# Reordering the norm work at the seam between the first feed-forward block and the mixer, with new square and add numbering

A Trainium2 kernel in raw Bass, reviewed for correctness before it was run.

## The reference

~~~python
import jax, jax.numpy as jnp
from jax import lax
import numpy as np
D_MODEL = 1024
BATCH = 1
SEQ = 1024
DEPTH = 1
DEC_BATCH = 8
DEC_SEQ = 4
PAST_LEN = 8192
PAGE_SIZE = 128
D_MIX = D_MODEL
D_CONV = D_MIX // 2
D_LRU = D_MIX - D_CONV
CONV_GROUPS = 8
LRU_HEADS = 8
LRU_HEAD_DIM = D_LRU // LRU_HEADS
CONV_WIDTH = 31
LRU_CONV_WIDTH = 4
LRU_C = 8.0
D_FF = 2816
D_PLE = 256
D_IN = 2 * D_CONV + 2 * D_LRU
EPS = 1e-6
FFN_RES_WEIGHT = 0.5
kernel_name = "hymba_conformer_rglru_macaron_step"
def rmsnorm(x, g):
    xf = x.astype(jnp.float32)
    y = xf * lax.rsqrt(jnp.mean(xf * xf, axis=-1, keepdims=True) + EPS)
    return (y * g.astype(jnp.float32)).astype(x.dtype)
def swiglu_ffn(x, w_gu, w_down):
    gu = x @ w_gu
    gate, up = jnp.split(gu, 2, axis=-1)
    return (jax.nn.silu(gate) * up) @ w_down
def causal_dwconv(xp, w, b):
    c = xp.shape[-1]
    y = lax.conv_general_dilated(xp, w[:, None, :].astype(xp.dtype), window_strides=(1,),
                                 padding='VALID', dimension_numbers=('NWC', 'WIO', 'NWC'),
                                 feature_group_count=c)
    return y + b
def lru_combine(left, right):
    a_l, b_l = left
    a_r, b_r = right
    return a_l * a_r, a_r * b_l + b_r
def mixer_block(x, conv_buf, lconv_buf, h0, pre_g, post_g, w_in, conv_w, conv_b, conv_norm_g,
                lru_conv_w, lru_conv_b, lru_wa, lru_ba, lru_wx, lru_bx, lru_lambda, w_out):
    bsz, t, _ = x.shape
    h = rmsnorm(x, pre_g)
    u = h @ w_in
    u_val, u_glu, u_x, u_gelu = jnp.split(u, [D_CONV, 2 * D_CONV, 2 * D_CONV + D_LRU], axis=-1)
    g = u_val * jax.nn.sigmoid(u_glu)
    gp = jnp.concatenate([conv_buf.astype(g.dtype), g], axis=1)
    c = causal_dwconv(gp, conv_w, conv_b)
    c = jax.nn.silu(rmsnorm(c, conv_norm_g))
    new_conv_buf = gp[:, -(CONV_WIDTH - 1):, :]
    xp = jnp.concatenate([lconv_buf.astype(u_x.dtype), u_x], axis=1)
    xc = causal_dwconv(xp, lru_conv_w, lru_conv_b)
    new_lconv_buf = xp[:, -(LRU_CONV_WIDTH - 1):, :]
    xh = xc.reshape(bsz, t, LRU_HEADS, LRU_HEAD_DIM)
    r = jax.nn.sigmoid(jnp.einsum('bthi,hij->bthj', xh, lru_wa).reshape(bsz, t, D_LRU) + lru_ba)
    i_g = jax.nn.sigmoid(jnp.einsum('bthi,hij->bthj', xh, lru_wx).reshape(bsz, t, D_LRU) + lru_bx)
    log_a = -LRU_C * r.astype(jnp.float32) * jax.nn.softplus(-lru_lambda.astype(jnp.float32))
    a = jnp.exp(log_a)
    bterm = jnp.sqrt(-jnp.expm1(2.0 * log_a)) * (i_g * xc).astype(jnp.float32)
    bterm = bterm.at[:, 0, :].add(a[:, 0, :] * h0.astype(jnp.float32))
    _, hs = lax.associative_scan(lru_combine, (a, bterm), axis=1)
    h_last = hs[:, -1, :].astype(h0.dtype)
    yb = hs.astype(x.dtype) * jax.nn.gelu(u_gelu)
    out = jnp.concatenate([c, yb], axis=-1) @ w_out
    return x + rmsnorm(out, post_g), new_conv_buf, new_lconv_buf, h_last
def decoder_layer(x, p, conv_buf, lconv_buf, h0, l,
                  ffn1_pre_g, ffn1_post_g, ffn1_w_gu, ffn1_w_down,
                  mix_pre_g, mix_post_g, w_in, conv_w, conv_b, conv_norm_g,
                  lru_conv_w, lru_conv_b, lru_wa, lru_ba, lru_wx, lru_bx, lru_lambda, w_out,
                  ffn2_pre_g, ffn2_post_g, ffn2_w_gu, ffn2_w_down,
                  ple_norm_g, ple_w_gate, ple_w_proj, ple_post_g):
    x = x + FFN_RES_WEIGHT * rmsnorm(swiglu_ffn(rmsnorm(x, ffn1_pre_g[l]), ffn1_w_gu[l], ffn1_w_down[l]),
                                     ffn1_post_g[l])
    x, cb, lcb, hl = mixer_block(x, conv_buf, lconv_buf, h0, mix_pre_g[l], mix_post_g[l], w_in[l],
                                 conv_w[l], conv_b[l], conv_norm_g[l], lru_conv_w[l], lru_conv_b[l],
                                 lru_wa[l], lru_ba[l], lru_wx[l], lru_bx[l], lru_lambda[l], w_out[l])
    x = x + FFN_RES_WEIGHT * rmsnorm(swiglu_ffn(rmsnorm(x, ffn2_pre_g[l]), ffn2_w_gu[l], ffn2_w_down[l]),
                                     ffn2_post_g[l])
    gate = jax.nn.sigmoid(rmsnorm(x, ple_norm_g[l]) @ ple_w_gate[l])
    e = p @ ple_w_proj[l]
    x = x + rmsnorm(gate * e, ple_post_g[l])
    return x, cb, lcb, hl
def setup_inputs(seed: int = 0) -> dict:
    key = jax.random.key(seed)
    ks = iter(jax.random.split(key, 40))
    f32 = jnp.float32
    def nrm(shape, scale):
        return jax.random.normal(next(ks), shape, f32) * scale
    def gain(shape):
        return 1.0 + 0.05 * jax.random.normal(next(ks), shape, f32)
    x_prompt = nrm((BATCH, SEQ, D_MODEL), 1.0)
    x_sample = nrm((DEC_BATCH, DEC_SEQ, D_MODEL), 1.0)
    cache_conv = nrm((DEPTH, DEC_BATCH, CONV_WIDTH - 1, D_CONV), 0.5)
    state_lru_conv = nrm((DEPTH, DEC_BATCH, LRU_CONV_WIDTH - 1, D_LRU), 0.5)
    state_lru_h = nrm((DEPTH, DEC_BATCH, D_LRU), 0.5)
    p_prompt = nrm((DEPTH, BATCH, SEQ, D_PLE), 1.0)
    p_sample = nrm((DEPTH, DEC_BATCH, DEC_SEQ, D_PLE), 1.0)
    u = jax.random.uniform(next(ks), (DEPTH, D_LRU), f32, minval=0.9, maxval=0.999)
    a0 = u ** (1.0 / LRU_C)
    lru_lambda = jnp.log(a0) - jnp.log1p(-a0)
    return {
        "x_prompt": x_prompt, "x_sample": x_sample,
        "cache_conv": cache_conv, "state_lru_conv": state_lru_conv, "state_lru_h": state_lru_h,
        "p_prompt": p_prompt, "p_sample": p_sample,
        "ffn1_pre_g": gain((DEPTH, D_MODEL)), "ffn1_post_g": gain((DEPTH, D_MODEL)),
        "ffn1_w_gu": nrm((DEPTH, D_MODEL, 2 * D_FF), D_MODEL ** -0.5),
        "ffn1_w_down": nrm((DEPTH, D_FF, D_MODEL), D_FF ** -0.5),
        "mix_pre_g": gain((DEPTH, D_MODEL)), "mix_post_g": gain((DEPTH, D_MODEL)),
        "w_in": nrm((DEPTH, D_MODEL, D_IN), D_MODEL ** -0.5),
        "conv_w": nrm((DEPTH, CONV_WIDTH, D_CONV), CONV_WIDTH ** -0.5),
        "conv_b": nrm((DEPTH, D_CONV), 0.01),
        "conv_norm_g": gain((DEPTH, D_CONV)),
        "lru_conv_w": nrm((DEPTH, LRU_CONV_WIDTH, D_LRU), LRU_CONV_WIDTH ** -0.5),
        "lru_conv_b": nrm((DEPTH, D_LRU), 0.01),
        "lru_wa": nrm((DEPTH, LRU_HEADS, LRU_HEAD_DIM, LRU_HEAD_DIM), LRU_HEAD_DIM ** -0.5),
        "lru_ba": nrm((DEPTH, D_LRU), 0.01),
        "lru_wx": nrm((DEPTH, LRU_HEADS, LRU_HEAD_DIM, LRU_HEAD_DIM), LRU_HEAD_DIM ** -0.5),
        "lru_bx": nrm((DEPTH, D_LRU), 0.01),
        "lru_lambda": lru_lambda,
        "w_out": nrm((DEPTH, D_MIX, D_MODEL), D_MIX ** -0.5),
        "ffn2_pre_g": gain((DEPTH, D_MODEL)), "ffn2_post_g": gain((DEPTH, D_MODEL)),
        "ffn2_w_gu": nrm((DEPTH, D_MODEL, 2 * D_FF), D_MODEL ** -0.5),
        "ffn2_w_down": nrm((DEPTH, D_FF, D_MODEL), D_FF ** -0.5),
        "ple_norm_g": gain((DEPTH, D_MODEL)),
        "ple_w_gate": nrm((DEPTH, D_MODEL, D_MODEL), D_MODEL ** -0.5),
        "ple_w_proj": nrm((DEPTH, D_PLE, D_MODEL), D_PLE ** -0.5),
        "ple_post_g": gain((DEPTH, D_MODEL)),
    }
def reference(x_prompt, x_sample, cache_conv, state_lru_conv, state_lru_h, p_prompt, p_sample,
              ffn1_pre_g, ffn1_post_g, ffn1_w_gu, ffn1_w_down,
              mix_pre_g, mix_post_g, w_in, conv_w, conv_b, conv_norm_g,
              lru_conv_w, lru_conv_b, lru_wa, lru_ba, lru_wx, lru_bx, lru_lambda, w_out,
              ffn2_pre_g, ffn2_post_g, ffn2_w_gu, ffn2_w_down,
              ple_norm_g, ple_w_gate, ple_w_proj, ple_post_g):
    dt = x_prompt.dtype
    xp, xs = x_prompt, x_sample
    conv_p, lconv_p, h_p = [], [], []
    conv_s, lconv_s, h_s = [], [], []
    for l in range(DEPTH):
        zc = jnp.zeros((BATCH, CONV_WIDTH - 1, D_CONV), dt)
        zl = jnp.zeros((BATCH, LRU_CONV_WIDTH - 1, D_LRU), dt)
        zh = jnp.zeros((BATCH, D_LRU), state_lru_h.dtype)
        xp, cb, lcb, hl = decoder_layer(
            xp, p_prompt[l], zc, zl, zh, l,
            ffn1_pre_g, ffn1_post_g, ffn1_w_gu, ffn1_w_down,
            mix_pre_g, mix_post_g, w_in, conv_w, conv_b, conv_norm_g,
            lru_conv_w, lru_conv_b, lru_wa, lru_ba, lru_wx, lru_bx, lru_lambda, w_out,
            ffn2_pre_g, ffn2_post_g, ffn2_w_gu, ffn2_w_down,
            ple_norm_g, ple_w_gate, ple_w_proj, ple_post_g)
        conv_p.append(cb); lconv_p.append(lcb); h_p.append(hl)
        xs, cb, lcb, hl = decoder_layer(
            xs, p_sample[l], cache_conv[l], state_lru_conv[l], state_lru_h[l], l,
            ffn1_pre_g, ffn1_post_g, ffn1_w_gu, ffn1_w_down,
            mix_pre_g, mix_post_g, w_in, conv_w, conv_b, conv_norm_g,
            lru_conv_w, lru_conv_b, lru_wa, lru_ba, lru_wx, lru_bx, lru_lambda, w_out,
            ffn2_pre_g, ffn2_post_g, ffn2_w_gu, ffn2_w_down,
            ple_norm_g, ple_w_gate, ple_w_proj, ple_post_g)
        conv_s.append(cb); lconv_s.append(lcb); h_s.append(hl)
    new_conv_p = jnp.stack(conv_p)
    new_lru_conv_p = jnp.stack(lconv_p)
    new_lru_h_p = jnp.stack(h_p)
    new_conv_s = jnp.stack(conv_s)
    new_lru_conv_s = jnp.stack(lconv_s)
    new_lru_h_s = jnp.stack(h_s)
    return (xp, xs, new_conv_p, new_lru_conv_p, new_lru_h_p, new_conv_s, new_lru_conv_s, new_lru_h_s)
_drawn_inputs = setup_inputs
def setup_inputs(seed=0):
    import zlib
    import numpy as np
    out = dict(_drawn_inputs(seed))
    spreads = {}
    factors = {'conv_b': 5.181,
     'lru_ba': 21.346,
     'lru_bx': 8.0,
     'ffn2_pre_g': 2.842,
     'ffn2_post_g': 4.067,
     'ple_norm_g': 19.666,
     'ple_post_g': 2.958}
    for name, (base, spread) in spreads.items():
        noise = np.random.default_rng([zlib.crc32(name.encode()), seed]).standard_normal(out[name].shape)
        drawn = base * np.exp(spread * noise) if base else spread * noise
        out[name] = __import__('jax').numpy.asarray(drawn.astype(out[name].dtype))
    for name, factor in factors.items():
        out[name] = (out[name] * factor).astype(out[name].dtype)
    return out
~~~

## The kernel before

This version passed the check below.

Parts that the change does not touch are left out, as marked.

~~~python
from contextlib import ExitStack
import concourse.bass as bass
from concourse import mybir
F32 = mybir.dt.float32
F32R = mybir.dt.float32r
ALU = mybir.AluOpType
ACT = mybir.ActivationFunctionType
P = 128
D = 1024
KT = D // P
FF = 2816
NJ = 4
PLE = 256
PT = PLE // P
SEQ, NB, DEC = 1024, 8, 4
TOK = SEQ + NB * DEC
NC = 3
C = TOK // NC
LAST = SEQ - 2 * C
CW, LW = 31, 4
CH, LH = CW - 1, LW - 1
BLK = 32
NBLK = 2 * NB + 1 + SEQ // BLK
NOUT = NBLK - 1
CG = 8
CSLOT = BLK // CG
EPS = 1e-6
G = 2
NI = FF // P // G
WIDE = 256
HALF = KT * WIDE // 2
PAIRS = KT // 2
SQ = 3
BANKS = 6
STEP = NC * (2 * G + KT)
VECTORS = [("ffn1_pre_g", 8), ("ffn1_post_g", 8), ("mix_pre_g", 8), ("mix_post_g", 8),
# ... lines 37 to 39 left out
ROW = {}
for _name, _n in VECTORS:
    ROW[_name] = sum(n for _, n in VECTORS[:len(ROW)])
NROWS = sum(n for _, n in VECTORS)
OUT_UNITS = ((0, 1, 2, 3), (2, 3, 4, 5), (4, 5, 6, 7))
def out_tiles(c):
    return [2 * (n % 4) + t for n in OUT_UNITS[c] for t in range(2)]
PLE_SEQ = [(c, n) for c in range(NC) for n in OUT_UNITS[c]]
def ring_plan():
# ... lines 49 to 89 left out
    put_ple(*PLE_SEQ[0], (0,))
    for c, (u, t) in enumerate(((0, 1), (1, 0), (1, 1))):
        for k in range(PT):
            put("pT", c, k)
# ... lines 94 to 108 left out
        for h in range(6):
            put("y", c, h)
    return at, n
NORMS = ([("pre1", c, KT) for c in range(NC)]
         + [(n, c, KT) for c in range(NC) for n in ("post1", "pre2")]
         + [("conv", c, NJ) for c in range(NC)]
         + [(n, c, KT) for c in range(NC) for n in ("post2", "pre3")]
         + [(n, c, KT) for c in range(NC) for n in ("post3", "pre4")]
         + [("post4", c, KT) for c in range(NC)])
NORM = {(n, c): i for i, (n, c, _) in enumerate(NORMS)}
TILES = [t for _, _, t in NORMS]
BEHIND = [i for i, (n, _, _) in enumerate(NORMS) if not n.startswith("pre")]
SQ0 = [sum(TILES[:i]) for i in range(len(TILES) + 1)]
ADD0 = [sum(t - 1 for t in TILES[:i]) for i in range(len(TILES) + 1)]
CHAIN = list(range(len(NORMS)))
CHAIN[NORM["pre3", 0]], CHAIN[NORM["post2", 1]] = NORM["post2", 1], NORM["pre3", 0]
POS = {i: n for n, i in enumerate(CHAIN)}
PAIR_SLOTS = ((0, 1), (2, 3, 4), (5, 6, 7), (8, 9, 10), (11, 12, 13), (14, 15))
def aux_plan():
    at, n = {}, 0
    first = NORM["conv", 0]
    def norm(i):
        nonlocal n
        at["norm", i] = n
        n += 1
        if i < NORM["post4", 1]:
            at["spread", i] = n
            n += 1
    for i in CHAIN[:first]:
        norm(i)
    for p, slots in enumerate(PAIR_SLOTS):
        for t in slots:
            at["conv", t] = n
            n += 1
        for x in (2 * p, 2 * p + 1):
            for which in "ri":
                at[which, x] = n
                n += 1
    for i in CHAIN[first:]:
        norm(i)
    return at
RING, RING_N = ring_plan()
AUX = aux_plan()
WIDE0 = {"ffn1": 0, "mix": 2 * NI, "ffn2": 2 * NI + 16, "ple": 4 * NI + 16}
N_WIDE = WIDE0["ple"] + 8
# ... lines 154 to 161 left out
EARLY = 5
# ... lines 163 to 178 left out
def build(nc, a, out):
    ctx = ExitStack()
    with ctx:
# ... lines 182 to 276 left out
        toep_dram = nc.dram_tensor("toeplitz", (NJ * P, 2, BLK, BLK), F32, kind="Internal").ap()
        ps = ctx.enter_context(nc.psum_tensor("ps", [P, BANKS, 512], F32))
        ps_aux = ctx.enter_context(nc.psum_tensor("ps_aux", [P, 2, 512], F32))
        def f32(t):
            return t.bitcast(F32)
        def oc_tile(c, m, n=1):
            return oc[:, m:m + n, :] if c == 0 else acc[:, m:m + n, cols(c - 1)]
        def acc_tile(c, m, n=1):
            return acc[:, m:m + n, cols(c)]
        def piece(i):
# ... lines 287 to 312 left out
        def sem(name):
            return ctx.enter_context(nc.semaphore(name))
# ... lines 315 to 388 left out
        IN_UNITS = [0, 2, 1, 3, 4, 5, 6, 7]
# ... lines 390 to 446 left out
        FIRST = NORM["conv", 0]
        GATED = 2 * FIRST
        LAST_GATED = AUX["i", 11] + 1 - GATED
# ... lines 450 to 455 left out
        def _(sp_eng):
# ... lines 457 to 535 left out
            eng.wait_ge(states_out, 64)
            eng.wait_ge(x_lo_done, 3 * PAIRS + PAIRS)
            ffn_loads(1)
            load_down(2 * NI, a["ple_w_proj"][0].rearrange("(t p) n -> p t n", p=P))
# ... lines 540 to 561 left out
        def _(eng):
# ... lines 563 to 589 left out
            def zero_blocks(j, n):
# ... lines 591 to 593 left out
                load_cache(j)
            def inverse_root(name, c):
                i = NORM[name, c]
                if POS[i] > 1:
                    eng.wait_ge(aux_full, AUX["spread", CHAIN[POS[i] - 2]] + 1)
                eng.wait_ge(mean_done, POS[i] + 1)
                eng.tensor_tensor(inverse(i), std[:, 8:11], std[:, 12:15], ALU.pow
                                  ).then_inc(root_done, 1)
            for c in range(NC):
                inverse_root("pre1", c)
            inverse_root("post1", 0)
            inverse_root("pre2", 0)
            inverse_root("post1", 1)
            eng.wait_ge(psum_full, RING["ffn", 0] + NI * STEP)
            zero_blocks(0, 0)
            zero_blocks(1, 1)
            inverse_root("pre2", 1)
            inverse_root("post1", 2)
            inverse_root("pre2", 2)
            eng.wait_ge(x_lo_done, 3 * PAIRS)
            eng.wait_ge(sq_done, SQ0[NORM["pre2", 2] + 1])
            eng.memset(toep_first[:, :, :, :], 0.0).then_inc(toep_zero, 1)
            eng.wait_ge(gw_lo_done, 1)
            eng.memset(toep_mid[:, :, :, :], 0.0).then_inc(toep_zero, 1)
            store_states(0)
            store_states(1)
            eng.wait_ge(conv_out[0], 16 * 12)
            eng.wait_ge(aux_full, AUX["conv", CSLOT - 1] + 1)
            load_cache(2)
            eng.wait_ge(gt_done, 6)
            zero_blocks(3, 2)
            store_states(2)
            store_states(3)
            for i in CHAIN[FIRST:]:
                inverse_root(*NORMS[i][:2])
        @block.tensor
        def _(eng):
            def bank(n, ncols=C):
                if n >= BANKS:
                    eng.wait_ge(psum_free, n - BANKS + 1)
# ... lines 634 to 640 left out
            def wide(s, k, t):
                sl = slice(k * WIDE + t * P, k * WIDE + t * P + P)
                return w_hi[s][:, sl], w_lo[s][:, sl]
            def tile_product(dst, s, t, c, mid=None, xs=(x_hi, x_lo)):
                for k in range(KT):
                    wh, wl = wide(s, k, t)
                    mm = passes(dst, wh, wl, xs[0][:, k, cols(c)], xs[1][:, k, cols(c)],
                                k == 0, k == KT - 1)
                    if k == KT - 1:
                        mm.then_inc(psum_full, 1)
                    if mid:
                        mid(k)
            def start_products(c, ts, mid=None):
                dsts = [bank(RING["first", c, t]) for t in ts]
                for k in range(KT):
                    if c == 0 and k % 4 == 0 and ts[0] != 3:
                        eng.wait_ge(wide_lo, ts[0] + k // 4 + 1)
                    eng.wait_ge(psum_free, RING["xT", c, k] + 1)
                    for dst, t in zip(dsts, ts):
                        wh, wl = wide(t // 2, k, t % 2)
                        mm = passes(dst, wh, wl, x_hi[:, k, cols(c)], x_lo[:, k, cols(c)],
                                    k == 0, k == KT - 1)
                        if k == KT - 1:
                            mm.then_inc(psum_full, 1)
                    if mid:
                        mid(k)
            def norm_sum(name, c):
                i = NORM[name, c]
                n = AUX["norm", i]
                eng.wait_ge(add_done, ADD0[i + 1])
                if i == FIRST:
                    eng.wait_ge(aux_free, LAST_GATED - 1)
                elif i > 0:
                    eng.wait_ge(mean_done, POS[i])
                if i == NORM["post4", 2]:
                    eng.wait_ge(spread_out, POS[NORM["post4", 0]] + 1)
                scale = ones[:, 0:1] if TILES[i] == KT else ones[:, 1:2]
                for q in range(3):
                    t0 = min(P * q, C - P)
                    mm = eng.matmul(ps_aux[:, n % 2, q:q + 1], ssum[:, i % 2, t0:t0 + P],
                                    scale, start=True, stop=True)
                mm.then_inc(aux_full, 1)
            def norm_spread(name, c):
                i = NORM[name, c]
                n = AUX["spread", i]
                eng.wait_ge(root_done, POS[i] + 1)
                if i == FIRST:
                    eng.wait_ge(aux_free, LAST_GATED)
                elif i > 0:
                    eng.wait_ge(spread_out, POS[i])
                for q in range(3):
# ... lines 692 to 696 left out
            def down_products(f, i, c, ms=range(KT), mid=None):
                Q = NI * NC * G * f
# ... lines 699 to 710 left out
            SPECS = [(0, 0), (0, 1), (1, 0), (1, 1)]
            def gate_products(f, i, c, mid=None, ts=range(4)):
                for t in ts:
                    s, h = SPECS[t]
# ... lines 715 to 723 left out
            def ffn_step(f, i):
# ... lines 725 to 727 left out
                for c in range(NC):
                    down_products(f, i, c)
            def ffn_first(f, x0, mid):
                for c in range(NC):
                    eng.wait_ge(x_lo_done, x0 + PAIRS * (c + 1))
                    gate_products(f, 0, c, mid=mid)
                    if c == 1:
# ... lines 735 to 738 left out
                down_products(f, 0, 2)
            def ffn_last(f, post, pre):
                i = NI - 1
                def in_gates(c, t, k):
# ... lines 743 to 776 left out
            features(0, range(4))
            eng.wait_ge(rows_in, 16 * (len(VECTORS) + 3))
            dst = bank(RING["params"], 512)
            eng.transpose(dst[:, 0:NROWS], rows[0:NROWS, 0:P], ident[0:NROWS, 0:NROWS])
# ... lines 781 to 787 left out
            for c in range(NC):
                def first_sums(k):
                    if k == 4:
                        norm_sum("pre1", c)
                    if k == 6:
                        norm_spread("pre1", c)
                def third(k):
                    if k in (2, 5):
# ... lines 796 to 806 left out
            with eng.Fori(1, NI - 1) as i:
                ffn_step(0, i)
            ffn_last(0, "post1", "pre2")
            def vg_group(c, ns, mid=None):
                dsts = [bank(RING["vg", c, n]) for n in ns]
                for k in range(KT):
                    if k % 2 == 0:
                        eng.wait_ge(x_lo_done, PAIRS * c + k // 2 + 1)
                    for dst, n in zip(dsts, ns):
                        wh, wl = wide(n // 2, k, n % 2)
                        mm = passes(dst, wh, wl, x_hi[:, k, cols(c)], x_lo[:, k, cols(c)],
                                    k == 0, k == KT - 1)
                        if k == KT - 1:
                            mm.then_inc(psum_full, 1)
                    if mid:
                        mid(k)
            def second_norms(k):
                if k == 6:
                    norm_sum("pre2", 1)
                if k == 7:
                    norm_spread("pre2", 1)
                    norm_sum("post1", 2)
                    norm_spread("post1", 2)
            def third_norms(k):
                if k == 4:
                    norm_sum("pre2", 2)
            eng.wait_ge(wide_lo, 2 * (WIDE0["mix"] + 1))
            eng.wait_ge(x_lo_done, PAIRS)
            for n in range(4):
                if n == 2:
                    eng.wait_ge(wide_lo, 2 * (WIDE0["mix"] + 2))
                tile_product(bank(RING["vg", 0, n]), n // 2, n % 2, 0)
            vg_group(1, (0, 1, 2, 3), second_norms)
            vg_group(2, (0, 1))
            vg_group(2, (2, 3), third_norms)
            def lru_gates(x):
                j, c, t = lru_tile(x)
                for g, which in enumerate("ri"):
                    n = AUX[which, x]
                    eng.wait_ge(aux_free, aux_gated(n - 2))
                    passes(ps_aux[:, n % 2, 0:C], gw_hi[:, g, j, :], gw_lo[:, g, j, :],
                           xc_hi[:, x % 2, :], xc_lo[:, x % 2, :], True, True
                           ).then_inc(aux_full, 1)
            def in_unit(u, behind=None, mid=None):
                eng.wait_ge(wide_lo, 2 * (WIDE0["mix"] + u + 1))
                for c in range(NC):
                    for t in range(2):
                        tile_product(bank(RING["in", u, c, t]), u % 2, t, c,
                                     mid and (lambda k: mid(c, t, k)))
                        if behind:
                            behind(2 * c + t)
            def conv_slot(t):
                j, s = divmod(t, CSLOT)
                n = AUX["conv", t]
                if t == 0:
                    eng.wait_ge(mean_done, FIRST)
                elif t == 1:
                    eng.wait_ge(spread_out, FIRST)
                else:
# ... lines 866 to 930 left out
            for c in range(NC):
                for n in OUT_UNITS[c]:
                    out_unit(c, n)
            def first_norms(c, t, k):
                if (c, t, k) == (1, 0, 0):
                    norm_sum("pre3", 1)
# ... lines 937 to 950 left out
            def p_features(c, k):
                if k in (2, 5):
                    eng.wait_ge(p_read, 16 * 10)
                    to_features(lambda i: p_in[:, i, :], RING["pT", c, k // 4], c, k // 4)
            def ple_gates(c, n, mid=None, ts=(0, 1)):
                v = WIDE0["ple"] + n
                eng.wait_ge(wide_lo, 2 * (v + 1))
                if n == OUT_UNITS[c][0]:
                    eng.wait_ge(x_lo_done, 6 * PAIRS + PAIRS * (c + 1))
                for t in ts:
                    tile_product(bank(RING["ple", c, n % 4, t]), v % 2, t, c,
                                 mid and (lambda k: mid(t, k)))
            def ple_proj(c, n):
                q = n % 4
                for t in range(2):
# ... lines 966 to 970 left out
                    mm.then_inc(psum_full, 1)
            def ple_unit(s, mid=None):
                ple_gates(*PLE_SEQ[s], mid)
                ple_proj(*PLE_SEQ[s])
# ... lines 975 to 1037 left out
        def _(eng):
            own = [0]
            def done(ins):
                own[0] += 1
                ins.then_inc(act_own, 1)
                eng.wait_ge(act_own, own[0])
            def split_half(v, h, s=None, gain=None, last_use=None):
                if s is None:
                    s, gain = v % 2, wide_gain(v)
                if last_use is None and v >= 2:
                    last_use = wide_last_use(v - 2)
                if last_use is not None and h == 0:
                    eng.wait_ge(psum_full, last_use)
                eng.wait_ge(raw_in[h], v * 16 + 16)
                if gain is None:
                    sl = slice(h * HALF, (h + 1) * HALF)
                    eng.activation(w_hi[s][:, sl], raw[:, sl], ACT.Copy).then_inc(wide_hi, 1)
                    return
                for k in range(4 * h, 4 * h + 4):
                    sl = slice(k * WIDE, (k + 1) * WIDE)
                    ins = eng.activation(w_hi[s][:, sl], raw[:, sl], ACT.Copy, scale=vec(gain, k))
                ins.then_inc(wide_hi, 1)
            def split_wide(v):
                for h in range(2):
                    split_half(v, h)
            def split_down(d, last_use=None):
                if last_use is not None:
                    eng.wait_ge(psum_full, last_use)
                eng.wait_ge(rawd_in, d * 16 + 16)
                eng.activation(wd_hi[:, :], rawd[:, :], ACT.Copy).then_inc(down_hi, 1)
            def square(i, m, src, src_sem=None, count=None, offset=0.0):
                if src_sem is not None:
                    eng.wait_ge(src_sem, count)
                if m == 0:
                    if i > 1:
                        eng.wait_ge(aux_full, AUX["norm", i - 2] + 1)
                    dst = ssum[:, i % 2, :]
                else:
                    n = ADD0[i] + m - 1
                    if n >= SQ:
                        eng.wait_ge(add_done, n - SQ + 1)
                    dst = sq[:, n % SQ, :]
                eng.activation(dst, src, ACT.Square, bias=offset).then_inc(sq_done, 1)
            def mean(name, c):
                i = NORM[name, c]
                n = AUX["norm", i]
                eng.wait_ge(aux_full, n + 1)
                if i > 0:
                    eng.wait_ge(root_done, POS[i])
                eng.activation(std[:, 8:11], ps_aux[:, n % 2, 0:3], ACT.Identity, bias=eps_t[:, :]
                               ).then_inc(mean_done, 1)
            def spread(name, c):
                i = NORM[name, c]
                n = AUX["spread", i]
                eng.wait_ge(aux_full, n + 1)
                eng.activation(rstd_tile(i), ps_aux[:, n % 2, 0:C], ACT.Copy).then_inc(spread_out, 1)
            def squares(name, c, src, sem_, count0):
                i = NORM[name, c]
                for m in range(TILES[i]):
                    square(i, m, src(m), sem_, count0 + m + 1)
            def apply_pair(name, c, x0, src, q):
                i = NORM[name, c]
                eng.wait_ge(x_new, x0 + PAIRS * c + q + 1)
                eng.activation(x_hi[:, 2 * q:2 * q + 2, cols(c)], src(c, 2 * q, 2), ACT.Copy
                               ).then_inc(x_hi_done, 1)
                for m in (2 * q, 2 * q + 1):
                    square(i, m, src(c, m)[:, 0, :])
            def silu(f, i, c, h):
                R, Q = RING["ffn", f], NI * NC * G * f
# ... lines 1107 to 1111 left out
            def hidden_hi(f, i, c, h):
                R, Q = RING["ffn", f], NI * NC * G * f
# ... lines 1114 to 1135 left out
            def halves(f, i):
                def next_half(s, h):
                    V = WIDE0[f"ffn{f + 1}"]
# ... lines 1139 to 1147 left out
            def ffn_step(f, i, hook=None):
# ... lines 1149 to 1152 left out
                for h in range(2):
                    halves(f, i)(1, h)
            def post_square(f, post, c, m):
                square(NORM[post, c], m, acc_tile(c, m)[:, 0, :], psum_free,
                       (NI - 1) * STEP + down_tile(f, NI - 1, c, m) + 1)
            def ffn_last(f, post, pre, x0):
                i = NI - 1
                half = halves(f, i)
# ... lines 1161 to 1215 left out
            for c in range(NC):
# ... lines 1217 to 1224 left out
                else:
                    hidden_chunk(0, 0, c, halves(0, 0), lambda at: at == "g0" and down_hi_part(0, 0))
            eng.wait_ge(half_done, 1)
            eng.activation(sp[:, 1, :], sp[:, 0, :], ACT.Exp).then_inc(sp_act, 1)
# ... lines 1229 to 1238 left out
            with eng.Fori(1, NI - 1) as i:
                ffn_step(0, i)
            ffn_last(0, "post1", "pre2", 0)
            def p_features(c):
                for k in range(PT):
                    n = RING["pT", c, k]
                    eng.wait_ge(psum_full, n + 1)
                    eng.activation(a_hi[:, k, cols(c)], ps[:, n % BANKS, 0:C], ACT.Copy
                                   ).then_inc(pt_hi, 1)
            def sigmoid_glu(n, ring_n):
                b = n % 2
                eng.wait_ge(psum_free, ring_n + 1)
                eng.activation(glu[:, b, :], glu[:, b, :], ACT.Sigmoid).then_inc(sig_done, 1)
            def glu_batch(c):
                for t in range(2):
                    sigmoid_glu(2 * c + t, RING["vg", c, 2 + t])
            def pre2_pair(c, q):
                apply_pair("pre2", c, 0, acc_tile, q)
            pre2_pair(1, 1)
            glu_batch(0)
            pre2_pair(1, 2)
            pre2_pair(1, 3)
            for m in range(KT):
                post_square(0, "post1", 2, m)
            mean("pre2", 1)
            spread("pre2", 1)
            mean("post1", 2)
            spread("post1", 2)
            pre2_pair(2, 0)
            glu_batch(1)
            for q in range(1, 4):
                pre2_pair(2, q)
            split_wide(WIDE0["mix"] + 2)
            mean("pre2", 2)
            spread("pre2", 2)
            glu_batch(2)
            eng.wait_ge(gate_in, 64)
            eng.activation(gw_hi[:, :, :, :], gate_raw[:, :, :, :], ACT.Copy).then_inc(gw_hi_done, 1)
            split_wide(WIDE0["mix"] + 3)
            def conv_evict(t):
                j, s = divmod(t, CSLOT)
                n = AUX["conv", t]
                eng.wait_ge(aux_full, n + 1)
                if s == 0 and j:
# ... lines 1283 to 1443 left out
            def first_down(c, m):
                n = down_tile(1, 0, c, m)
                if m == 0:
                    eng.wait_ge(x_lo_done, 3 * PAIRS + PAIRS * (c + 2))
                    eng.wait_ge(psum_free, n)
                eng.wait_ge(psum_full, n + 1)
# ... lines 1450 to 1565 left out
        def _(eng):
# ... lines 1567 to 1571 left out
            def done(ins):
                mark(ins)
                eng.wait_ge(dve_own, own[0])
            def bank(n):
                eng.wait_ge(psum_full, n + 1)
                return ps[:, n % BANKS, 0:C]
            def bank_at(reg, n):
                eng.wait_ge(psum_full, reg + (n + 1))
                return ps[:, n % BANKS, 0:C]
            def split_tile(v, k, s=None, gain=None):
                if s is None:
                    s, gain = v % 2, wide_gain(v)
                h = k // 4
                if k % 4 == 0:
                    eng.wait_ge(wide_hi, v * 2 + (h + 1))
                    if gain is None:
                        sl = slice(h * HALF, (h + 1) * HALF)
                        eng.tensor_tensor(w_lo[s][:, sl], raw[:, sl], f32(w_hi[s][:, sl]),
                                          ALU.subtract).then_inc(wide_lo, 1)
                if gain is None:
                    return
                sl = slice(k * WIDE, (k + 1) * WIDE)
                ins = eng.scalar_tensor_tensor(w_lo[s][:, sl], raw[:, sl], vec(gain, k),
                                               f32(w_hi[s][:, sl]), ALU.mult, ALU.subtract)
                if k % 4 == 3:
                    ins.then_inc(wide_lo, 1)
            def split_half(v, h):
                for k in range(4 * h, 4 * h + 4):
                    split_tile(v, k)
            def split_wide(v):
                for h in range(2):
                    split_half(v, h)
            def split_down(d):
                eng.wait_ge(down_hi, d + 1)
                eng.tensor_tensor(wd_lo[:, :], rawd[:, :], f32(wd_hi[:, :]), ALU.subtract
                                  ).then_inc(down_lo, 1)
            def add_square(i, m):
                eng.wait_ge(sq_done, SQ0[i] + m + 1)
                if ADD0[i] + m - 1 > 0:
                    eng.wait_ge(add_done, ADD0[i] + m - 1)
                eng.tensor_tensor(ssum[:, i % 2, :], ssum[:, i % 2, :], sq[:, (ADD0[i] + m - 1) % SQ, :],
                                  ALU.add
                                  ).then_inc(add_done, 1)
            def add_squares(name, c):
                i = NORM[name, c]
                for m in range(1, TILES[i]):
                    add_square(i, m)
            def rstd(name, c):
                i = NORM[name, c]
                eng.wait_ge(spread_out, POS[i] + 1)
                return rstd_tile(i)
            def bank_last(n):
                eng.wait_ge(psum_free, n)
                return bank(n)
            def apply_pair(post, c, x0, src, gain, pre, q, mid=None):
                r, m, two = rstd(post, c), 2 * q, src(c, 2 * q, 2)
                n = mark(eng.tensor_tensor(two, two, r.unsqueeze(1).broadcast_to([P, 2, C]),
                                           ALU.mult))
                eng.wait_ge(dve_own, n)
                for h in range(2):
                    t = src(c, m + h)[:, 0, :]
                    n = mark(eng.scalar_tensor_tensor(t, t, gain(m + h),
                                                      f32(x_hi[:, m + h, cols(c)]),
                                                      ALU.mult, ALU.add))
                if mid:
                    mid()
                eng.wait_ge(dve_own, n)
                eng.tensor_tensor(two, two, f32(x_lo[:, m:m + 2, cols(c)]), ALU.add
                                  ).then_inc(x_new if pre else y_fin, 1)
                for p in ((q - 1, q) if q == 3 else (q - 1,)):
                    if pre and p >= 0:
                        eng.wait_ge(x_hi_done, x0 + PAIRS * c + p + 1)
                        eng.tensor_tensor(x_lo[:, 2 * p:2 * p + 2, cols(c)], src(c, 2 * p, 2),
                                          f32(x_hi[:, 2 * p:2 * p + 2, cols(c)]), ALU.subtract
                                          ).then_inc(x_lo_done, 1)
                        for k in (2 * p, 2 * p + 1):
                            if k:
                                add_square(NORM[pre, c], k)
            def scaled(f, i, c, h, up):
                R, Q = RING["ffn", f], NI * NC * G * f
                q, off = NC * G * i + (Q + 2 * c + h), gate_tile(f, i, c, 2 * up + h)
                src = bank_at(i * STEP, off)
                if f or not isinstance(i, int) or i or c:
                    eng.wait_ge(prod_done if up else silu_done, q - 1)
                eng.tensor_tensor((tmp_u if up else tmp_g)[:, h, :], src, rstd_pre[:, cols(c)],
                                  ALU.mult).then_inc(psum_free, 1)
            def hidden(f, i, c, h):
                R, Q = RING["ffn", f], NI * NC * G * f
                q, n = NC * G * i + (Q + 2 * c + h), STEP * i + gate_tile(f, i, c, 2 + h)
                eng.wait_ge(silu_done, q + 1)
# ... lines 1662 to 1666 left out
            def hidden_lo(f, i, c, h):
                q = NC * G * i + (NI * NC * G * f + 2 * c + h)
                eng.wait_ge(a_hi_done, q + 1)
                eng.tensor_tensor(a_lo[:, h, cols(c)], tmp_a[:, h, :], f32(a_hi[:, h, cols(c)]),
                                  ALU.subtract).then_inc(a_lo_done, 1)
            def hidden_chunk(f, i, c, next_tile, hook=None):
                hook = hook or (lambda at: None)
                if isinstance(i, int) and i == 0:
                    rstd(f"pre{1 + 2 * f}", c)
                scaled(f, i, c, 0, 0)
                hook("g0")
# ... lines 1678 to 1697 left out
            def tiles(f, i):
                def next_tile(s, k):
                    V = WIDE0[f"ffn{f + 1}"]
# ... lines 1701 to 1721 left out
            def down_sums(f, i):
                for c in range(NC):
                    for m in range(KT):
# ... lines 1725 to 1730 left out
                        if c == 1:
                            tiles(f, i)(1, m)
            def half_gain(f):
                return lambda m: half_g[:, KT * f + m:KT * f + m + 1]
            def ffn_last(f, post, pre, x0):
                i = NI - 1
                def pair(c, q, mid=None):
                    apply_pair(post, c, x0, acc_tile, half_gain(f), pre, q, mid)
                def take(c, t):
# ... lines 1740 to 1831 left out
                done(eng.tensor_scalar(sp[:, 5, :], sp[:, 4, :], 1.0 / 17, 1.0 / 15, ALU.mult, ALU.add))
                for d in (13, 11, 9, 7, 5, 3, 1):
                    done(eng.tensor_tensor(sp[:, 5, :], sp[:, 5, :], sp[:, 4, :], ALU.mult))
                    done(eng.tensor_scalar(sp[:, 5, :], sp[:, 5, :], 1.0 / d, None, ALU.add))
                done(eng.tensor_tensor(sp[:, 5, :], sp[:, 5, :], sp[:, 3, :], ALU.mult))
                done(eng.tensor_scalar(sp[:, 2, :], sp[:, 2, :], 0.0, None, ALU.max))
                done(eng.scalar_tensor_tensor(sp[:, 5, :], sp[:, 5, :], 2.0, sp[:, 2, :], ALU.mult,
                                              ALU.add))
                done(eng.tensor_scalar(sp[:, 6, :], sp[:, 5, :], -8.0, None, ALU.mult))
                done(eng.tensor_scalar(sp[:, 7, :], sp[:, 5, :], 8.0, None, ALU.mult))
            def low(c, k):
                n = RING["xT", c, k]
                eng.wait_ge(sq_done, SQ0[NORM["pre1", c]] + k + 1)
                eng.tensor_tensor(x_lo[:, k, cols(c)], ps[:, n % BANKS, 0:C],
                                  f32(x_hi[:, k, cols(c)]), ALU.subtract
                                  ).then_inc(psum_free, 1)
            def low_and_sum(c, ks):
                for k in ks:
                    low(c, k)
                    if k:
                        add_square(NORM["pre1", c], k)
            def behind_gates(c, at):
                if at == "g1":
                    low_and_sum(c, range(6))
                if at == "u0":
# ... lines 1857 to 1859 left out
            vectors()
            add_square(0, 1)
            split_half(0, 0)
            split_half(0, 1)
            for k in range(4, KT):
                low(0, k)
                add_square(0, k - 2)
            add_square(0, 6)
            add_square(0, 7)
            split_half(1, 0)
            split_half(1, 1)
            for c in range(2):
                hidden_chunk(0, 0, c, None, lambda at: behind_gates(c + 1, at))
            hidden_chunk(0, 0, 2, tiles(0, 0), lambda at: at == "g0" and split_down(0))
            constants()
            down_sums(0, 0)
# ... lines 1876 to 1885 left out
            def put_g(c, j, src, r, op_in1=None):
# ... lines 1887 to 1894 left out
                ins.then_inc(psum_free, 1)
            def value(n, c, j):
                put_g(c, j, bank(n), rstd("pre2", c))
            def glu_gate(n, c, j):
                b = glu_n[0] % 2
                src = bank(n)
                if glu_n[0] >= 2:
                    eng.wait_ge(glu_done, glu_n[0] - 1)
                eng.tensor_tensor(glu[:, b, :], src, rstd("pre2", c), ALU.mult
                                  ).then_inc(psum_free, 1)
                glu_n[0] += 1
            def glu_mult(k, c, j):
# ... lines 1907 to 1913 left out
                        dst, dst, glu[:, k % 2, w:C].rearrange("p (b t) -> p b t", b=NB), ALU.mult)
                ins.then_inc(glu_done, 1)
            def values(c):
                for t in range(2):
                    value(RING["vg", c, t], c, t)
            def glu_gates(c):
                for t in range(2):
                    glu_gate(RING["vg", c, 2 + t], c, t)
            def glu_mults(c):
                for j in range(2):
                    eng.wait_ge(psum_free, RING["vg", c, j] + 1)
                    glu_mult(2 * c + j, c, j)
            def post1_pair(c, q):
                apply_pair("post1", c, 0, acc_tile, half_gain(0), "pre2", q)
            eng.wait_ge(psum_full, RING["vg", 0, 0] + 1)
            eng.memset(gsrc[0][:, SEQ:], 0.0)
            eng.memset(gsrc[1][:, SEQ:], 0.0)
            values(0)
            post1_pair(1, 1)
            glu_gates(0)
            post1_pair(1, 2)
            post1_pair(1, 3)
            glu_mults(0)
            for m in range(1, KT):
                add_square(NORM["post1", 2], m)
            values(1)
            glu_gates(1)
            post1_pair(2, 0)
            post1_pair(2, 1)
            glu_mults(1)
            post1_pair(2, 2)
            post1_pair(2, 3)
            split_wide(WIDE0["mix"] + 2)
            values(2)
            glu_gates(2)
            glu_mults(2)
            eng.wait_ge(psum_full, RING["ffn", 0] + NI * STEP)
            eng.memset(gate_raw[:, :, :, :], 0.0).then_inc(gate_zero, 1)
            def to_blocks(j):
                eng.wait_ge(glu_done, 6 * (j // 2 + 1))
                if j == 2:
                    eng.wait_ge(aux_full, AUX["conv", CSLOT - 1] + 1)
                    eng.wait_ge(conv_out[0], 16 * 12)
                else:
# ... lines 1958 to 1974 left out
            eng.tensor_tensor(gw_lo[:, :, :, :], gate_raw[:, :, :, :], f32(gw_hi[:, :, :, :]),
                              ALU.subtract).then_inc(gw_lo_done, 1)
            split_wide(WIDE0["mix"] + 3)
            for c in range(NC):
# ... lines 1979 to 2294 left out
_INS = ["x_prompt", "x_sample", "cache_conv", "state_lru_conv", "state_lru_h", "p_prompt",
# ... lines 2296 to 2300 left out
_OUTS = [("y_prompt", (1, SEQ, D)), ("y_sample", (NB, DEC, D)), ("conv_p", (1, 1, CH, NJ * P)),
# ... lines 2302 to 2304 left out
def kernel(**inputs):
# ... lines 2306 to 2310 left out
    for name in _INS:
        arr = _np.ascontiguousarray(inputs[name])
        arrays[f"in_{name}_dram"] = arr
        ins[name] = nc.dram_tensor(f"in_{name}_dram", arr.shape, mybir.dt.from_np(arr.dtype),
                                   kind="ExternalInput").ap()
    for i, (name, shape) in enumerate(_OUTS):
        outs[name] = nc.dram_tensor(f"out_{i}_dram", shape, F32, kind="ExternalOutput").ap()
# ... lines 2318 to 2321 left out
~~~

## The change

The change moves the `post1` norm of chunk 2 ahead of the rest of the `pre2` norm of chunk 1, so that its sum and spread run inside the first mixer products and chunk 2's residual pairs can start earlier. The prefix sums `SQ0` and `ADD0` become lookup tables `SQ_AT` and `ADD_AT`, built from an explicit `square_order()`, and `CHAIN` swaps the two norms. The tensor, scalar, vector and GpSimd streams are rearranged to follow the new order. `pair_low` is split out of `apply_pair` so that the low half of a pair can be issued on its own.

~~~diff
--- before.py
+++ after.py
@@ -117,12 +117,24 @@
          + [("post4", c, KT) for c in range(NC)])
 NORM = {(n, c): i for i, (n, c, _) in enumerate(NORMS)}
 TILES = [t for _, _, t in NORMS]
 BEHIND = [i for i, (n, _, _) in enumerate(NORMS) if not n.startswith("pre")]
-SQ0 = [sum(TILES[:i]) for i in range(len(TILES) + 1)]
-ADD0 = [sum(t - 1 for t in TILES[:i]) for i in range(len(TILES) + 1)]
+SEAM, SEAM_POST = NORM["pre2", 1], NORM["post1", 2]
+assert SEAM_POST == SEAM + 1
+def square_order():
+    out = []
+    for i, t in enumerate(TILES):
+        if i == SEAM:
+            out += [(i, 0), (i, 1)] + [(SEAM_POST, m) for m in range(KT)]
+            out += [(i, m) for m in range(2, t)]
+        elif i != SEAM_POST:
+            out += [(i, m) for m in range(t)]
+    return out
+SQ_AT = {im: n for n, im in enumerate(square_order())}
+ADD_AT = {im: n for n, im in enumerate(im for im in square_order() if im[1])}
 CHAIN = list(range(len(NORMS)))
 CHAIN[NORM["pre3", 0]], CHAIN[NORM["post2", 1]] = NORM["post2", 1], NORM["pre3", 0]
+CHAIN[SEAM], CHAIN[SEAM_POST] = SEAM_POST, SEAM
 POS = {i: n for n, i in enumerate(CHAIN)}
 PAIR_SLOTS = ((0, 1), (2, 3, 4), (5, 6, 7), (8, 9, 10), (11, 12, 13), (14, 15))
 def aux_plan():
     at, n = {}, 0
@@ -606,13 +618,13 @@
             inverse_root("post1", 1)
             eng.wait_ge(psum_full, RING["ffn", 0] + NI * STEP)
             zero_blocks(0, 0)
             zero_blocks(1, 1)
+            inverse_root("post1", 2)
             inverse_root("pre2", 1)
-            inverse_root("post1", 2)
             inverse_root("pre2", 2)
             eng.wait_ge(x_lo_done, 3 * PAIRS)
-            eng.wait_ge(sq_done, SQ0[NORM["pre2", 2] + 1])
+            eng.wait_ge(sq_done, SQ_AT[NORM["pre2", 2], KT - 1] + 1)
             eng.memset(toep_first[:, :, :, :], 0.0).then_inc(toep_zero, 1)
             eng.wait_ge(gw_lo_done, 1)
             eng.memset(toep_mid[:, :, :, :], 0.0).then_inc(toep_zero, 1)
             store_states(0)
@@ -666,9 +678,9 @@
                         mid(k)
             def norm_sum(name, c):
                 i = NORM[name, c]
                 n = AUX["norm", i]
-                eng.wait_ge(add_done, ADD0[i + 1])
+                eng.wait_ge(add_done, ADD_AT[i, TILES[i] - 1] + 1)
                 if i == FIRST:
                     eng.wait_ge(aux_free, LAST_GATED - 1)
                 elif i > 0:
                     eng.wait_ge(mean_done, POS[i])
@@ -819,26 +831,29 @@
                         if k == KT - 1:
                             mm.then_inc(psum_full, 1)
                     if mid:
                         mid(k)
+            def first_norms(n, k):
+                if (n, k) == (2, 5):
+                    norm_sum("post1", 2)
+                if (n, k) == (3, 3):
+                    norm_spread("post1", 2)
             def second_norms(k):
-                if k == 6:
+                if k == 0:
                     norm_sum("pre2", 1)
-                if k == 7:
+                if k == 1:
                     norm_spread("pre2", 1)
-                    norm_sum("post1", 2)
-                    norm_spread("post1", 2)
             def third_norms(k):
                 if k == 4:
                     norm_sum("pre2", 2)
             eng.wait_ge(wide_lo, 2 * (WIDE0["mix"] + 1))
             eng.wait_ge(x_lo_done, PAIRS)
             for n in range(4):
                 if n == 2:
                     eng.wait_ge(wide_lo, 2 * (WIDE0["mix"] + 2))
-                tile_product(bank(RING["vg", 0, n]), n // 2, n % 2, 0)
-            vg_group(1, (0, 1, 2, 3), second_norms)
-            vg_group(2, (0, 1))
+                tile_product(bank(RING["vg", 0, n]), n // 2, n % 2, 0, lambda k: first_norms(n, k))
+            vg_group(1, (0, 1, 2, 3))
+            vg_group(2, (0, 1), second_norms)
             vg_group(2, (2, 3), third_norms)
             def lru_gates(x):
                 j, c, t = lru_tile(x)
                 for g, which in enumerate("ri"):
@@ -1072,9 +1087,9 @@
                     if i > 1:
                         eng.wait_ge(aux_full, AUX["norm", i - 2] + 1)
                     dst = ssum[:, i % 2, :]
                 else:
-                    n = ADD0[i] + m - 1
+                    n = ADD_AT[i, m]
                     if n >= SQ:
                         eng.wait_ge(add_done, n - SQ + 1)
                     dst = sq[:, n % SQ, :]
                 eng.activation(dst, src, ACT.Square, bias=offset).then_inc(sq_done, 1)
@@ -1253,22 +1268,23 @@
                 for t in range(2):
                     sigmoid_glu(2 * c + t, RING["vg", c, 2 + t])
             def pre2_pair(c, q):
                 apply_pair("pre2", c, 0, acc_tile, q)
-            pre2_pair(1, 1)
-            glu_batch(0)
-            pre2_pair(1, 2)
-            pre2_pair(1, 3)
             for m in range(KT):
                 post_square(0, "post1", 2, m)
+            mean("post1", 2)
+            pre2_pair(1, 1)
+            spread("post1", 2)
+            pre2_pair(1, 2)
+            glu_batch(0)
+            pre2_pair(1, 3)
+            pre2_pair(2, 0)
             mean("pre2", 1)
+            pre2_pair(2, 1)
             spread("pre2", 1)
-            mean("post1", 2)
-            spread("post1", 2)
-            pre2_pair(2, 0)
+            pre2_pair(2, 2)
             glu_batch(1)
-            for q in range(1, 4):
-                pre2_pair(2, q)
+            pre2_pair(2, 3)
             split_wide(WIDE0["mix"] + 2)
             mean("pre2", 2)
             spread("pre2", 2)
             glu_batch(2)
@@ -1605,12 +1621,13 @@
                 eng.wait_ge(down_hi, d + 1)
                 eng.tensor_tensor(wd_lo[:, :], rawd[:, :], f32(wd_hi[:, :]), ALU.subtract
                                   ).then_inc(down_lo, 1)
             def add_square(i, m):
-                eng.wait_ge(sq_done, SQ0[i] + m + 1)
-                if ADD0[i] + m - 1 > 0:
-                    eng.wait_ge(add_done, ADD0[i] + m - 1)
-                eng.tensor_tensor(ssum[:, i % 2, :], ssum[:, i % 2, :], sq[:, (ADD0[i] + m - 1) % SQ, :],
+                n = ADD_AT[i, m]
+                eng.wait_ge(sq_done, SQ_AT[i, m] + 1)
+                if n:
+                    eng.wait_ge(add_done, n)
+                eng.tensor_tensor(ssum[:, i % 2, :], ssum[:, i % 2, :], sq[:, n % SQ, :],
                                   ALU.add
                                   ).then_inc(add_done, 1)
             def add_squares(name, c):
                 i = NORM[name, c]
@@ -1622,9 +1639,17 @@
                 return rstd_tile(i)
             def bank_last(n):
                 eng.wait_ge(psum_free, n)
                 return bank(n)
-            def apply_pair(post, c, x0, src, gain, pre, q, mid=None):
+            def pair_low(pre, c, x0, src, p):
+                eng.wait_ge(x_hi_done, x0 + PAIRS * c + p + 1)
+                eng.tensor_tensor(x_lo[:, 2 * p:2 * p + 2, cols(c)], src(c, 2 * p, 2),
+                                  f32(x_hi[:, 2 * p:2 * p + 2, cols(c)]), ALU.subtract
+                                  ).then_inc(x_lo_done, 1)
+                for k in (2 * p, 2 * p + 1):
+                    if k:
+                        add_square(NORM[pre, c], k)
+            def apply_pair(post, c, x0, src, gain, pre, q, mid=None, lows=None):
                 r, m, two = rstd(post, c), 2 * q, src(c, 2 * q, 2)
                 n = mark(eng.tensor_tensor(two, two, r.unsqueeze(1).broadcast_to([P, 2, C]),
                                            ALU.mult))
                 eng.wait_ge(dve_own, n)
@@ -1637,17 +1662,13 @@
                     mid()
                 eng.wait_ge(dve_own, n)
                 eng.tensor_tensor(two, two, f32(x_lo[:, m:m + 2, cols(c)]), ALU.add
                                   ).then_inc(x_new if pre else y_fin, 1)
-                for p in ((q - 1, q) if q == 3 else (q - 1,)):
+                if lows is None:
+                    lows = (q - 1, q) if q == 3 else (q - 1,)
+                for p in lows:
                     if pre and p >= 0:
-                        eng.wait_ge(x_hi_done, x0 + PAIRS * c + p + 1)
-                        eng.tensor_tensor(x_lo[:, 2 * p:2 * p + 2, cols(c)], src(c, 2 * p, 2),
-                                          f32(x_hi[:, 2 * p:2 * p + 2, cols(c)]), ALU.subtract
-                                          ).then_inc(x_lo_done, 1)
-                        for k in (2 * p, 2 * p + 1):
-                            if k:
-                                add_square(NORM[pre, c], k)
+                        pair_low(pre, c, x0, src, p)
             def scaled(f, i, c, h, up):
                 R, Q = RING["ffn", f], NI * NC * G * f
                 q, off = NC * G * i + (Q + 2 * c + h), gate_tile(f, i, c, 2 * up + h)
                 src = bank_at(i * STEP, off)
@@ -1840,9 +1861,9 @@
                 done(eng.tensor_scalar(sp[:, 6, :], sp[:, 5, :], -8.0, None, ALU.mult))
                 done(eng.tensor_scalar(sp[:, 7, :], sp[:, 5, :], 8.0, None, ALU.mult))
             def low(c, k):
                 n = RING["xT", c, k]
-                eng.wait_ge(sq_done, SQ0[NORM["pre1", c]] + k + 1)
+                eng.wait_ge(sq_done, SQ_AT[NORM["pre1", c], k] + 1)
                 eng.tensor_tensor(x_lo[:, k, cols(c)], ps[:, n % BANKS, 0:C],
                                   f32(x_hi[:, k, cols(c)]), ALU.subtract
                                   ).then_inc(psum_free, 1)
             def low_and_sum(c, ks):
@@ -1922,28 +1943,31 @@
             def glu_mults(c):
                 for j in range(2):
                     eng.wait_ge(psum_free, RING["vg", c, j] + 1)
                     glu_mult(2 * c + j, c, j)
-            def post1_pair(c, q):
-                apply_pair("post1", c, 0, acc_tile, half_gain(0), "pre2", q)
+            def post1_pair(c, q, lows=None):
+                apply_pair("post1", c, 0, acc_tile, half_gain(0), "pre2", q, lows=lows)
             eng.wait_ge(psum_full, RING["vg", 0, 0] + 1)
             eng.memset(gsrc[0][:, SEQ:], 0.0)
             eng.memset(gsrc[1][:, SEQ:], 0.0)
-            values(0)
-            post1_pair(1, 1)
-            glu_gates(0)
-            post1_pair(1, 2)
-            post1_pair(1, 3)
-            glu_mults(0)
+            pair_low("pre2", 1, 0, acc_tile, 0)
+            value(RING["vg", 0, 0], 0, 0)
             for m in range(1, KT):
                 add_square(NORM["post1", 2], m)
+            value(RING["vg", 0, 1], 0, 1)
+            post1_pair(1, 1, ())
+            glu_gate(RING["vg", 0, 2], 0, 0)
+            post1_pair(1, 2)
+            glu_gate(RING["vg", 0, 3], 0, 1)
+            post1_pair(1, 3)
+            post1_pair(2, 0)
+            glu_mults(0)
+            post1_pair(2, 1)
+            post1_pair(2, 2)
             values(1)
             glu_gates(1)
-            post1_pair(2, 0)
-            post1_pair(2, 1)
+            post1_pair(2, 3)
             glu_mults(1)
-            post1_pair(2, 2)
-            post1_pair(2, 3)
             split_wide(WIDE0["mix"] + 2)
             values(2)
             glu_gates(2)
             glu_mults(2)
~~~

## The check

The check is the build for the chip, then a run in the instruction-level simulator with its race detector on. The run must end, and the outputs must be finite and agree with the reference within bounds. The ways it can end:

A. it passes
B. a data race: two accesses to the same memory (SBUF, PSUM or DRAM) that nothing orders, a PSUM bank conflict among them
C. a semaphore race: a wait that different increments can meet, or an increment or clear that is not ordered with a wait and can change what the wait sees
D. deadlock or hang: instructions wait on each other for ever, whether the build finds the cycle, the simulator stops, or the run times out
E. NaN or inf turns up in an output or on the way
F. wrong values: finite, but they differ from the reference by more than the check allows
G. a read of memory that was never written or still holds another tile's data, or an access out of bounds
H. the build refuses the kernel: no space, an operand or instruction that the hardware rules do not allow, or a check of the builder such as low-precision accumulation
I. the chip stops the program with an error

## The review, before the run

Indices: `pre2` 1 is norm 6, `post1` 2 is norm 7 and `pre2` 2 is norm 8. The swapped chain puts 7 at position 6 and 6 at position 7. AUX becomes norm 7 = 12, spread 7 = 13, norm 6 = 14, spread 6 = 15, norm 8 = 16, spread 8 = 17. Conv still starts at 18.

**Order against numbering.**
- `square_order()` gives (6,0),(6,1),(7,0..7),(6,2..7),(8,0..7). ScalarE issues pair (1,0) before the visible section, then eight `post_square`, pairs (1,1) to (1,3), then chunk 2. This matches.
- VectorE adds (6,1) in `pair_low("pre2", 1, 0, acc_tile, 0)`, then (7,1..7). Pair (1,2) adds (6,2),(6,3), pair (1,3) adds (6,4..7), then norm 8 follows. `post1_pair(1, 1, ())` skips exactly the low already done. This matches `ADD_AT`.
- Mean, root and spread run 7, 6, 8 on ScalarE, GpSimd and TensorE, as `POS` requires.

**Deadlock, the riskiest area.** Let A = `ADD_AT[6,1]` and B = `ADD_AT[8,1]` = A+14.
- `norm_sum("post1", 2)` in product n=2 needs add_done A+8. VectorE needs only `vg 0 0` and ScalarE's squares for that.
- Root 7 sits behind the two `zero_blocks` calls, whose visible gate is the end of the feed-forward products. `norm_spread` at n=3, k=3 can therefore proceed.
- The tight place is `pre2_pair(2,0)`. Square (8,0) waits for aux_full 15, which is `norm_sum("pre2", 1)`. TensorE issues that after k=0 of `vg_group(2, (0, 1), second_norms)`, which first waits for x_lo_done 9.
- That low is in `post1_pair(2,1)` and needs x_hi_done 9. `apply_pair` increments x_hi_done before the blocked square, and `pair_low` increments x_lo_done before `add_square(8,1)`. No cycle forms.
- Spread 6 at k=1 needs root_done 8. ScalarE's `mean("pre2", 1)` comes before pair (2,1), so that holds.
- Square ring: (6,5) needs (6,2) added, (8,5) needs (8,2), and (8,7) needs (8,4). Each add comes from a low whose x_hi_done is already signalled.
- Banks: taking the vg tiles as consecutive in the ring, `vg 2 1` needs `vg 0 3` freed, and `vg 2 2` needs `vg 1 0`. Both are freed without help from later products.

**Shared buffers.**
- `ssum`: (7,0) waits for norm 5, (8,0) for norm 6, (9,0) for norm 7, each through `AUX["norm", i - 2]`.
- `ps_aux`: for norms 6 to 8, sums use bank 0 behind mean_done, spreads bank 1 behind spread_out. These waits keep the two engines out of one bank at once, the collision the Trainium skill's PSUM page describes.
- `std`: `mean` waits for root_done at `POS[i]`.
- `inverse(i)`: even if indexed by `i % 2`, mean 7 follows aux_full 13, so spread 5 has finished reading.
- `rstd_tile`: spread 7 now lands while `post1` 1 is still being applied, so one shared post buffer would break. `BEHIND` numbers the post norms 1 and 2, which points to alternating buffers. The body of `rstd_tile` is not shown.
- `acc` chunk 2: the squares finish before spread_out 7, which gates the in-place `post1_pair(2, q)`.
- `x_lo` early write: x_hi_done orders it after pair (1,0), and the `vg 0 0` wait orders it after TensorE's old reads.
- `glu`: the third gate waits for glu_done 1, and `glu_mults(0)` comes first.

**Build and Python.** The second `first_norms` is bound later, and the lambda is called at once. Every visible `SQ0` and `ADD0` use is replaced; a hidden leftover would be a name error. Operand shapes are unchanged.

**Numerics.** Each norm still adds its tiles in the same order. GpSimd's wait on `SQ_AT["pre2" 2, last] + 1` equals the old total.

Least trusted: the unseen `rstd_tile`, then the (8,0) wait.

A 86%, B 4%, C 1%, D 4%, E 0.5%, F 2%, G 0.5%, H 2%, I 0%.

Forecast: A

## The result

The version passed the check. It also gave the right result on a Trainium2 chip.

## An earlier try

An earlier version of this change deadlocked:

~~~text
DeadlockException: Deadlock detected!
simulate(): machine quiescent with 40 timeline(s) still parked — deadlock:
  core 0 I-10592: parked on SemWait { wait: SyncWait { sync_type: semaphore, id: 124, ant_name: Some("spread_out"), wait_mode: sem_ge_imm, wait_value: Some(8), wait_reg: None }, receive_overhead_ns: 7 }
  core 0 I-10594: parked on DeviceAcquire { device: Engine { engine: DVE, component: WAIT_STAGE }, role: OTHER, parts: DeviceParts { mask: 65535, mode: 0 } }
  core 0 I-220: parked on SemWait { wait: SyncWait { sync_type: semaphore, id: 146, ant_name: Some("gate_zero"), wait_mode: sem_ge_imm, wait_value: Some(1), wait_reg: None }, receive_overhead_ns: 0 }
  core 0 I-2715: parked on DeviceAcquire { device: Engine { engine: PE, component: WAIT_STAGE }, role: OTHER, parts: DeviceParts { mask: 65535, mode: 0 } }
  core 0 I-2715: parked on SemWait { wait: SyncWait { sync_type: semaphore, id: 127, ant_name: Some("x_lo_done"), wait_mode: sem_ge_imm, wait_value: Some(10), wait_reg: None }, receive_overhead_ns: 29 }
  core 0 I-2716: parked on DeviceAcquire { device: Engine { engine: PE, component: WAIT_STAGE }, role: OTHER, parts: DeviceParts { mask: 65535, mode: 0 } }
[cut]
~~~

From that version to this one:

~~~diff
--- before.py
+++ after.py
@@ -832,21 +832,21 @@
                             mm.then_inc(psum_full, 1)
                     if mid:
                         mid(k)
             def first_norms(n, k):
                 if (n, k) == (2, 5):
                     norm_sum("post1", 2)
                 if (n, k) == (3, 3):
                     norm_spread("post1", 2)
             def second_norms(k):
+                if k == 0:
+                    norm_sum("pre2", 1)
                 if k == 1:
-                    norm_sum("pre2", 1)
-                if k == 3:
                     norm_spread("pre2", 1)
             def third_norms(k):
                 if k == 4:
                     norm_sum("pre2", 2)
             eng.wait_ge(wide_lo, 2 * (WIDE0["mix"] + 1))
             eng.wait_ge(x_lo_done, PAIRS)
             for n in range(4):
                 if n == 2:
                     eng.wait_ge(wide_lo, 2 * (WIDE0["mix"] + 2))
@@ -1956,21 +1956,21 @@
             value(RING["vg", 0, 1], 0, 1)
             post1_pair(1, 1, ())
             glu_gate(RING["vg", 0, 2], 0, 0)
             post1_pair(1, 2)
             glu_gate(RING["vg", 0, 3], 0, 1)
             post1_pair(1, 3)
             post1_pair(2, 0)
             glu_mults(0)
             post1_pair(2, 1)
+            post1_pair(2, 2)
             values(1)
             glu_gates(1)
-            post1_pair(2, 2)
             post1_pair(2, 3)
             glu_mults(1)
             split_wide(WIDE0["mix"] + 2)
             values(2)
             glu_gates(2)
             glu_mults(2)
             eng.wait_ge(psum_full, RING["ffn", 0] + NI * STEP)
             eng.memset(gate_raw[:, :, :, :], 0.0).then_inc(gate_zero, 1)
             def to_blocks(j):
~~~

## Why

The riskiest place is the spread of `pre2` chunk 1, which is norm 6. Before the change it was issued inside `vg_group(1, ...)`, ahead of the mixer products' waits on chunk 2's low halves. Now it is issued inside `vg_group(2, (0, 1), second_norms)`, between waits on chunk 2's low halves.

**The earlier try.**
- On TensorE, `mid(k)` runs after the products of `k`. The waits in that group are `eng.wait_ge(x_lo_done, PAIRS * c + k // 2 + 1)`: 9 at k=0, 10 at k=2, 11 at k=4 and 12 at k=6. `norm_spread` came after k=3, so it stood behind the wait for 10.
- On VectorE, `post1_pair(2, 1)` does low 0 (count 9), and `post1_pair(2, 2)` does low 1 (count 10). In between stood `values(1)`, whose `rstd("pre2", 1)` waits for `spread_out` at POS 7 + 1 = 8. `post1_pair(2, 2)` came only after it.
- VectorE therefore waited for a spread that TensorE had not issued, and TensorE waited for a low that VectorE had not reached. The log shows both ends: `spread_out` 8 and `x_lo_done` 10. ScalarE's `spread("pre2", 1)`, the link between them, is inferred from the code. `gate_zero` is incremented later on VectorE, so the wait on it is a consequence.

**What holds now.** The spread comes after k=1, before the wait for 10. `post1_pair(2, 2)` comes before `values(1)`. By the code each edit breaks this cycle by itself. Neither was run alone.

**The other waits near it.**
- Square (8,0) waits for aux_full 15, the sum of norm 6, which is issued after k=0. That product needs low 0, and low 0 needs x_hi_done 9. `apply_pair` issues the copy that signals x_hi_done before the square, so the loop stays open.
- As written, with its lows attached, `post1_pair(2, 3)` must remain behind `glu_gates(1)`. Its low 3 needs x_hi_done 12 from `pre2_pair(2, 3)`, which ScalarE issues after `glu_batch(1)`. That batch waits for the banks `glu_gates(1)` frees. Moving the pair ahead would close a new cycle (not run).

**Numbering.** `sq_done` and `add_done` only count, so their thresholds must follow issue order. ScalarE issues (6,0), (6,1), (7,0..7), (6,2..7), and VectorE adds in that order without each m=0. `square_order()` lists exactly this. With the old prefix sums, (7,1) would be numbered six later than it is issued, and its waits would refer to other squares (not run); its `sq` slot would stay the same, since six is a multiple of `SQ` = 3. The interleaved sums do not mix, because `ssum[:, i % 2, :]` puts 6 and 7 in different halves.

**Low 0 of chunk 1.** It is done once, by `pair_low("pre2", 1, 0, acc_tile, 0)`. The empty tuple in `post1_pair(1, 1, ())` stops a second subtraction, increment and add. Without it every later count of `x_lo_done` and `add_done` would be off (not run).

**Chain.** `CHAIN` swaps 6 and 7. GpSimd's roots, ScalarE's means and spreads and TensorE's sums are all reordered to 7, 6, 8, so the `POS` thresholds are met by the intended increments.

The evidence does not settle which edit was needed. The indexing inside `rstd_tile` and `inverse` is in lines left out; the pass supports it, but no line printed proves it. Any gain in speed is also not shown.

## On a chip

The version also gave the right result on a Trainium2 chip, so one chip run agrees with the simulator. The Trainium skill's page "PSUM — Partial Sum Buffer" says the hardware neither arbitrates nor stalls when two engines meet in one bank and quadrant. Safety under other timings therefore rests on waits in the code such as `mean_done` and `spread_out`, not on that one run.

## The review in hindsight

The forecast was right. Its closest step was walking square (8,0) back through aux_full 15, x_lo_done 9 and x_hi_done 9, and seeing that `apply_pair` signals x_hi_done "before the blocked square". The counts for AUX, A and B also hold.

There is one real gap. The walk stopped at x_lo_done 9. The review says "Spread 6 at k=1 needs root_done 8" and closes the point. It never asks who waits for that spread, or what stands behind that waiter. The waiter is `values(1)` on VectorE, and the next low TensorE needs, count 10 at k=2, is in `post1_pair(2, 2)`. The earlier try hung exactly there. The order is safe in this version, but the review did not show it.

The same holds for x_lo_done 12: `glu_batch(1)` stands between ScalarE's last two pairs of chunk 2, and the review does not name it. The place it trusted second least, the (8,0) wait, is one step from where the earlier try hung.

## What to carry to other kernels

When work on one engine moves from one product group into the next, list every wait that now stands before it. For each such wait, find the increment that meets it and read what stands ahead of that increment in its own engine's order. In the earlier try a spread issued after k=3 instead of after k=1, with one residual pair placed behind the spread's consumer, was enough for a deadlock. Where semaphores only count, rebuild the numbering from the new issue order on every engine that waits or increments.
